# A change to a kernel

A Trainium2 kernel in Tile. Each change is traced through the code before it is run; then its result is given, and at the end why.

## The inputs

From the reference program:

~~~python
D_MODEL = 1024
BATCH = 1
SEQ = 1024
DEPTH = 1
DEC_BATCH = 1
DEC_SEQ = 32
PAST_LEN = 512
CHUNK = 64
Q_BLOCK = 128
H_A = 8
NOPE = 64
ROPE = 32
DV = 64
Q_RANK = 384
KV_RANK = 256
ROPE_BASE = 10000.0
H_B = 8
D_HB = 64
D_FF = 2816
CONV_W = 3
EPS = 1e-6
NEG = -1e30
MLA_SCALE = (NOPE + ROPE) ** -0.5
SB_SCALE = D_HB ** -0.5
IN_SPLITS = [int(v) for v in np.cumsum([Q_RANK, KV_RANK, ROPE, H_B * D_HB, H_B * D_HB, H_B * D_HB, D_MODEL])]
N_IN = Q_RANK + KV_RANK + ROPE + 3 * H_B * D_HB + 2 * D_MODEL
kernel_name = "mla_stickbreaking_gated_hybrid_streaming_step"
_drawn_inputs = setup_inputs
def setup_inputs(seed: int = 0) -> dict:
    key = jax.random.key(seed)
    ks = iter(jax.random.split(key, 40))
    nrm = lambda shape, s=1.0: jax.random.normal(next(ks), shape, jnp.float32) * s
    gain = lambda n: 1.0 + nrm((DEPTH, n), 0.05)
    L = DEPTH
    return {
        "x_prompt": nrm((BATCH, SEQ, D_MODEL)),
        "x_sample": nrm((DEC_BATCH, DEC_SEQ, D_MODEL)),
        "cache_mla_ckv": nrm((L, DEC_BATCH, PAST_LEN, KV_RANK)),
        "cache_mla_krope": nrm((L, DEC_BATCH, PAST_LEN, ROPE)),
        "cache_sb_k": nrm((L, DEC_BATCH, PAST_LEN, H_B, D_HB)),
        "cache_sb_v": nrm((L, DEC_BATCH, PAST_LEN, H_B, D_HB)),
        "state_ffn_conv": nrm((L, DEC_BATCH, CONV_W - 1, 2 * D_FF)),
        "c_prompt": nrm((BATCH, D_MODEL)),
        "c_sample": nrm((DEC_BATCH, D_MODEL)),
        "w_ada": nrm((L, D_MODEL, 6 * D_MODEL), D_MODEL ** -0.5),
        "b_ada": nrm((L, 6 * D_MODEL), 0.01),
        "g_pre_mix": gain(D_MODEL),
        "g_post_mix": gain(D_MODEL),
        "g_pre_ffn": gain(D_MODEL),
        "g_post_ffn": gain(D_MODEL),
        "w_in": nrm((L, D_MODEL, N_IN), D_MODEL ** -0.5),
        "g_q_lat": gain(Q_RANK),
        "w_uq": nrm((L, Q_RANK, H_A * (NOPE + ROPE)), Q_RANK ** -0.5),
        "g_kv_lat": gain(KV_RANK),
        "w_uk": nrm((L, KV_RANK, H_A * NOPE), KV_RANK ** -0.5),
        "w_uv": nrm((L, KV_RANK, H_A * DV), KV_RANK ** -0.5),
        "w_proj_a": nrm((L, H_A * DV, D_MODEL), (H_A * DV) ** -0.5),
        "w_proj_b": nrm((L, H_B * D_HB, D_MODEL), (H_B * D_HB) ** -0.5),
        "w_out": nrm((L, D_MODEL, D_MODEL), D_MODEL ** -0.5),
        "w_up": nrm((L, D_MODEL, 2 * D_FF), D_MODEL ** -0.5),
        "conv_w": nrm((L, CONV_W, 2 * D_FF), CONV_W ** -0.5),
        "conv_b": nrm((L, 2 * D_FF), 0.01),
        "w_down": nrm((L, D_FF, D_MODEL), D_FF ** -0.5),
    }
def setup_inputs(seed=0):
    import zlib
    import numpy as np
    out = dict(_drawn_inputs(seed))
    spreads = {}
    factors = {'cache_mla_krope': 2.693, 'b_ada': 3.413, 'g_q_lat': 8.0, 'conv_b': 8.0}
    for name, (base, spread) in spreads.items():
        noise = np.random.default_rng([zlib.crc32(name.encode()), seed]).standard_normal(out[name].shape)
        drawn = base * np.exp(spread * noise) if base else spread * noise
        out[name] = __import__('jax').numpy.asarray(drawn.astype(out[name].dtype))
    for name, factor in factors.items():
        out[name] = (out[name] * factor).astype(out[name].dtype)
    return out
~~~

## The kernel

This version passes the check below. Parts that the changes do not touch are left out, as marked.

~~~python
import numpy as np
from contextlib import ExitStack
from itertools import chain, cycle
import concourse.bass as bass
import concourse.tile as tile
from concourse import mybir
F32 = mybir.dt.float32
F32R = mybir.dt.float32r
BF16 = mybir.dt.bfloat16
AF = mybir.ActivationFunctionType
ALU = mybir.AluOpType
AX = mybir.AxisListType
PSUM = bass.MemoryType.PSUM
DRAM = bass.MemoryType.DRAM
P = 128
D = 1024
KT = 8
TP = 1024
TS = 32
T = TP + TS
# ... lines 21 to 24 left out
FF = 2816
NCH = FF // P
# ... lines 27 to 33 left out
HC = 528
UT = 1060
PARTS = ((0, 0, 96), (96, 80, 16), (112, 64, 16))
class K:
# ... lines 38 to 44 left out
    BUFS = {"A": 5, "Q": 3, "big": 3, "o": 2, "QZ": 1, "t": 5, "mh": 4, "ml": 4, "dh": 3, "dl": 3, "ada": 1, "G": 1, "Gs": 1, "xs": 1, "jk": 1, "s": 3, "pv": 1, "tr": 2, "mm": 2, "KSm": 1, "VSm": 1, "ObH": 1, "ObL": 1}
    def tl(self, pool, shape, dt=F32, tag=None, bufs=None):
        return pool.tile(shape, dt, tag=tag, name=self.nm(tag or "t"), bufs=bufs or self.BUFS.get(tag))
# ... lines 48 to 51 left out
    def lo(self, out, full, hi):
        return self.nc.vector.tensor_tensor(out, full, hi.bitcast(F32), ALU.subtract)
    def mm3(self, ps, lh, ll, rh, rl, start, stop):
# ... lines 55 to 57 left out
        self.pe = m(ps, ll, rh, start=False, stop=stop).ins
# ... lines 59 to 65 left out
    def wsplit(self, raw, n=1024):
        h = self.tl(self.W, [P, 1024], F32R, "wh")
        l = self.tl(self.W, [P, 1024], F32R, "wl")
        self.hi(h[:, :n], raw[:, :n])
        self.lo(l[:, :n], raw[:, :n], h[:, :n])
        return h, l
# ... lines 72 to 197 left out
    def ada_half(self, hf, wp, tp):
        nc, a = self.nc, self.a
        acc = self.tl(tp, [P, 256], F32, f"ada{hf}")
        ps = self.bank("s")
        for k in range(KT):
            last = hf == 1 and k >= KT - 2
            w = self.tl(*((self.W, [P, 1024]) if last else (wp, [P, 2 * 512])), F32, "wr").rearrange("p (v n) -> p v n", v=2)
            nc.sync.dma_start(w, a["w_ada"][0, k * P : (k + 1) * P].rearrange("p (v h n) -> p v h n", v=6, h=2)[:, 0:2, hf])
# ... lines 206 to 213 left out
        for c in range(2):
            k = slice(4 * hf + c, 4 * hf + 4, 2)
# ... lines 216 to 218 left out
        self.gain(self.g1, 1, 0, 4 * hf, 4)
    def norm_T(self, t0, xs, g, sv, tp, k0=0, k1=KT):
        nc = self.nc
        if t0 < 8:
            n = len(xs) * P
            m = 512 // n
            c = slice(t0 * P, t0 * P + n)
            for k in range(k0, k1, m):
                tr = self.bank("tr")
                f = self.tl(tp, [P, 512], F32, "hf").rearrange("p (k c) -> p k c", k=m)
                for e in range(m):
                    kc = slice((k + e) * P, (k + e) * P + P)
                    for j, x in enumerate(xs):
# ... lines 232 to 242 left out
        else:
            tr = self.bank("tr")
            for c in range(2):
                nc.tensor.transpose(tr[:, c * P : c * P + P], xs[0][:, c * P : c * P + P], self.idt)
            f = self.tl(tp, [P, 512], F32, "hf")[:, :256].rearrange("p (k t) -> p k t", t=TS)
# ... lines 248 to 253 left out
            self.lo(l, f, h)
    def quarters(self, dst, src, eng=None):
        for j in range(4):
            c = slice(j * 256, j * 256 + 256)
            if dst.shape[0] == P:
                (eng or self.nc.sync).dma_start(dst[32 * j : 32 * j + 32], src[:, c])
            else:
                eng.dma_start(dst[:, c], src[32 * j : 32 * j + 32])
    def rstd_s(self, f, tp):
        nc = self.nc
        junk = self.tl(tp, [P, 512], F32, "hf")[:, :256]
# ... lines 265 to 277 left out
    def stage_h(self):
# ... lines 279 to 281 left out
        with self.tc.tile_pool(name="st_h", bufs=2, reuse_waits="tile") as tp, self.tc.tile_pool(name="wada", bufs=8, reuse_waits="tile") as wp:
# ... lines 283 to 289 left out
            def norm(t, hf):
                self.norm_T(t, xts[t : t + 4] if t < 8 else [xs], self.g1, 0, tp, 4 * hf, 4 * hf + 4)
# ... lines 292 to 304 left out
            xs = self.tl(tp, [P, 256], F32, "xs")
            self.quarters(xs, a["x_sample"][0], nc.gpsimd)
            nc.gpsimd.dma_start(self.sel, a["k_sel"])
            self.ada_half(1, wp, tp)
            nc.vector.tensor_scalar(xs, xs, self.rstd_s(xs, tp), None, ALU.mult)
# ... lines 310 to 313 left out
    def mtile(self, wh, wl, xh, xl, blocks, nk, tags="mm"):
# ... lines 315 to 322 left out
    def w_in_tile(self, c0):
# ... lines 324 to 326 left out
        h, l = self.wsplit(raw)
# ... lines 328 to 338 left out
    def sb_pair(self, p):
# ... lines 340 to 343 left out
        wh, wl = self.w_in_tile(q0)
# ... lines 345 to 358 left out
        wh, wl = self.w_in_tile(k0)
# ... lines 360 to 364 left out
        self.lo(KLe[0:64, s], kf[0:64, s], KHe[0:64, s])
        self.lo(KLo[64:128, s], kf[64:128, s], KHo[64:128, s])
# ... lines 367 to 369 left out
        def ev_out(name, after=None):
# ... lines 371 to 385 left out
        wh, wl = self.w_in_tile(v0)
# ... lines 387 to 410 left out
    ORDER = """
# ... lines 412 to 417 left out
        k3.0a d3.0a f1 a3.1a x3.0b T2.1 E3.0a V2.2 D h2.1 c3.0b T2.0 e3.1a S3.1b h2.0 f1 v2.1 l3.1a f1 v2.0
        a3.1b f1 x3.1a W f1 d3.0b V2.1 c3.1a G V2.0 E3.0b f1 o2 S4.0 w e3.1b f1 a4.0 f1 l3.1b f1 p2 e4.0 k3.1a
        d3.1a l4.0 f2 x3.1b E3.1a f1 x4.0 c3.1b f1 S4.1 G T3.3 c4.0 a4.1 T3.2 h3.3 d3.1b f1 e4.1 v3.3 h3.2 f1
        d4.0 f1 E3.1b v3.2 S5.0 l4.1 f1 E4.0 x4.1 a5.0 V3.3 c4.1 e5.0 V3.2 l5.0 d4.1 T3.1 E4.1 x5.0 T3.0 h3.1 f1
        c5.0 h3.0 S5.1 S6.0a v3.1 a5.1 f1 v3.0 a6.0a T4.0 e5.1 f1 d5.0 h4.0 V3.1 E5.0 v4.0 f1 l5.1 V3.0 G x5.1
        S6.0b e6.0a f1 o3 c5.1 a6.0b f1 l6.0a e6.0b f1 p3 l6.0b d5.1 f2 x6.0b E5.1 V4.0 x6.0a D f1 o4 c6.0a
# ... lines 424 to 428 left out
        E7.1a f1 D c7.1b f2 T7.3 d7.1b T7.2 h7.3 f1 E7.1b v7.3 f1 h7.2 f1 v7.2 f1 G V7.3 Q T7.1 V7.2 h7.1 f1
        v7.1 T7.0 f1 h7.0 f1 v7.0 V7.1 f2 V7.0 f1 o7 f1 p7 f2 G f7 G
# ... lines 431 to 434 left out
        tiles, banks, seen = {}, {}, {}
# ... lines 436 to 478 left out
    def sums(self, V, out, tiles):
        nc, turned, pv, res = self.nc, {}, {}, {}
        def do(k, x, h, u):
# ... lines 482 to 488 left out
            elif k == "v":
                tr, ph, pl = turned[x]
                self.lo(pl[:, c0:], tr[:, c0:], ph[:, c0:])
# ... lines 492 to 544 left out
    ORDER_A = """
# ... lines 546 to 548 left out
        h1.0 v1.1 f2 v1.0 f M3.0b V1.1 G M3.1a V1.0 T2.2 m3.0 o1 T2.1 E3.0a p1 f h2.2 f h2.1 v2.2 f E3.0b S3.1b
        v2.1 V2.2 s3.0 M3.1b T2.0 R3.0 V2.1 m3.1 c3.0 S4.0a h2.0 f M4.0a E3.1a f v2.0 f G f E3.1b S4.0b s3.1
        R3.1 V2.0 C3.1 S4.1a o2 M4.0b f p2 T3.3 m4.0 M4.1a G T3.2 E4.0a f h3.3 f h3.2 v3.3 f E4.0b S4.1b v3.2
        V3.3 s4.0 M4.1b T3.1 R4.0 V3.2 m4.1 c4.0 S5.0a h3.1 T3.0 M5.0a f E4.1a v3.1 f I f2 V3.1 S5.0b G i h3.0
        f2 E4.1b f G f v3.0 x s4.1 S5.1a M5.0b R4.1 m5.0 V3.0 C4.1 E5.0a x E5.0b M5.1a x o3 s5.0 p3 T4.3 R5.0
# ... lines 554 to 559 left out
    ORDER_L = """
# ... lines 561 to 563 left out
        r V1.1 v1.0 f C2.1 W f M3.0b V1.0 T2.2 w o1 T2.1 h2.2 p1 f m3.0 h2.1 M3.1a f q f v2.2 G f E3.0a v2.1
        T2.0 E3.0b V2.2 r h2.0 Y s3.0 R3.0 c3.0 v2.0 V2.1 Y V2.0 Y f o2 f2 p2 Y f2 G f Y q S3.1b G r S4.0a M3.1b
        Y M4.0a f Y m3.1 f E3.1a f Y f E3.1b S4.0b G s3.1 Y f R3.1 M4.0b f C3.1 Y m4.0 E4.0a T3.3 Y T3.2 E4.0b Y
# ... lines 567 to 575 left out
        tiles, banks, stats = {}, {}, {}
# ... lines 577 to 711 left out
    def gates(self, ms):
# ... lines 713 to 734 left out
        def do(kind):
# ... lines 736 to 747 left out
            else:
                self.lo(w[0][1], raw.pop(0), w[0][0])
# ... lines 750 to 814 left out
    def stage_lat(self):
# ... lines 816 to 837 left out
        def ckv_out():
            for k in range(2):
                self.hi(self.CPh[k], fc[k][:, :TP])
                self.lo(self.CPl[k], fc[k][:, :TP], self.CPh[k])
# ... lines 842 to 862 left out
        for c in range(2):
            for d0, s0, n in ((32 * c, 0, 32), (64 + 32 * c, 16, 16), (80 + 32 * c, 0, 16)):
                self.hi(hv[:, :, d0 : d0 + n], rv[:, :, s0 : s0 + n])
                self.lo(lv[:, :, d0 : d0 + n], rv[:, :, s0 : s0 + n], hv[:, :, d0 : d0 + n])
# ... lines 867 to 917 left out
    def stage_mla(self):
# ... lines 919 to 927 left out
        def expansion(p, banks="mm"):
# ... lines 929 to 943 left out
            def low():
                for d0, s0, n in PARTS:
                    self.lo(w[3][:, :, :, d0 : d0 + n], rq[:, :, :, s0 : s0 + n], w[2][:, :, :, d0 : d0 + n])
                self.lo(w[1][:, 768:1024], raw[:, 576:832], w[0][:, 768:1024])
# ... lines 948 to 962 left out
            def q_low():
                QL.append(self.tl(O, [P, T], F32R, "QL")[:, :TP])
                self.lo(QL[-1], qf[len(QL) - 1][:, :TP], QH[len(QL) - 1])
# ... lines 966 to 983 left out
            def k_low():
                ps, e, c = kb[k_done[1]]
                k_done[1] += 1
                self.lo(KLs[e][0:64, c], ps, KHs[e][0:64, c])
# ... lines 988 to 991 left out
        def values(hf, raw, gt):
            h, l = self.split_to(AB[1 - hf], raw, 512)
            Vs = [self.tl(O, [P, 2 * T], F32R, "V")[:, : 16 * P].rearrange("r (t h d) -> r t h d", t=8, h=2)
                  for _ in range(2)]
            for t in range(0, 8, 2):
# ... lines 997 to 1003 left out
                for q in range(2):
                    self.hi(Vs[q][:, t : t + 2, :, 0:64], pv[:, :, q])
                    self.lo(Vs[q][:, t : t + 2, :, 64:128], pv[:, :, q], Vs[q][:, t : t + 2, :, 0:64])
            return Vs
        AB = [[self.tl(self.W, [P, 1024], F32R, g) for g in ("wh", "wl")] for _ in range(2)]
        load_values = lambda hf: self.wload([(0, 512, a["w_uv"][0, :, hf * 256 : hf * 256 + 256]
# ... lines 1010 to 1021 left out
        self.lo(KLs[0][64:128], self.KRp[64:128], KHs[0][64:128])
# ... lines 1023 to 1030 left out
        for p in range(4):
# ... lines 1032 to 1054 left out
            if p == 3:
                v = self.tl(O, [P, 2 * T], F32R, "V")
                o3 = v[:, :T], v[:, T:]
                def split(o, r, c):
                    self.hi(o3[0][r, c], o[r])
                    yield
                    self.lo(o3[1][r, c], o[r], o3[0][r, c])
# ... lines 1062 to 1105 left out
        for k in ks:
# ... lines 1107 to 1109 left out
            self.lo(self.xl[k], f, self.xh[k])
# ... lines 1111 to 1121 left out
        with self.tc.issue_after(self.exp.ins):
# ... lines 1123 to 1126 left out
    def mla_sample_keys(self, M):
# ... lines 1128 to 1133 left out
        for k in range(2):
# ... lines 1135 to 1138 left out
            self.lo(C[1][k], tr, C[0][k])
        new = self.CN.rearrange("p (k c) -> p k c", k=2)
        self.hi(N[0], new)
        self.lo(N[1], new, N[0])
# ... lines 1143 to 1221 left out
    def split_proj(self, raw):
        return [x[:, :512].rearrange("p (k c) -> p k c", k=4) for x in self.wsplit(raw, 512)]
    def split_to(self, w, raw, n=1024):
        self.hi(w[0][:, :n], raw[:, :n])
        self.lo(w[1][:, :n], raw[:, :n], w[0][:, :n])
        return w
    def proj_b(self, M, AB):
# ... lines 1229 to 1232 left out
        def operands():
            h = done[0] // 6
            ob[:] = [self.tl(M, [P, 4, HC], F32R, g) for g in ("ObH", "ObL")]
            for k in range(4):
# ... lines 1237 to 1239 left out
                self.lo(ob[1][:, k], f, ob[0][:, k])
# ... lines 1241 to 1250 left out
        def low():
            x = raw.pop(0)
            self.lo(w[-1][1], x[:, : w[-1][1].shape[-1]], w[-1][0])
# ... lines 1254 to 1272 left out
    def natural(self, facc, lhs, ws, first, done=None, sample=None, tiles=range(8)):
# ... lines 1274 to 1286 left out
        for t in tiles:
            for h in range(2):
# ... lines 1289 to 1293 left out
                else:
                    self.added[h] = nc.vector.tensor_tensor(facc[t][:, hs], facc[t][:, hs], ps, ALU.add).ins
                if done:
                    done(t, h)
                if (t, h) == (1, 0) and done:
                    sample()
    def natural_s(self, facc, lhs, ws, first, done=None):
        nc = self.nc
        ps = self.bank("pv")
        mm = [(x, w) for x, wl in zip(lhs, ws) for w in wl]
        for i, (x, w) in enumerate(mm):
            for j in range(4):
                nc.tensor.matmul(ps[32 * j : 32 * j + 32, :256], x, w[:, j * 256 : j * 256 + 256],
                                 start=i == 0, stop=i == len(mm) - 1)
        if first:
            nc.scalar.copy(facc[8], ps[:, :256])
        else:
            nc.vector.tensor_tensor(facc[8], facc[8], ps[:, :256], ALU.add)
        if done:
            done(8)
    def new_facc(self, pool):
        return [pool.tile([P, D] if t < 8 else [P, 256], F32, name=self.nm("facc")) for t in range(9)]
    def dsplit(self, pool, raw, tags="dh dl"):
        h, l = (self.tl(pool, [P, D], F32R, g) for g in tags.split())
        self.hi(h, raw)
        self.lo(l, raw, h)
        return h, l
    def gate_rows(self, i, gname, G, Gs, tmp, tmps):
        nc, g = self.nc, self.a[gname][0]
        nc.sync.dma_start(G, self.gtd[i, 0].partition_broadcast(P))
        nc.sync.dma_start(tmp, g.partition_broadcast(P))
        nc.vector.tensor_tensor(G, G, tmp, ALU.mult)
        for j in range(4):
            r, c = slice(32 * j, 32 * j + 32), slice(256 * j, 256 * j + 256)
            nc.sync.dma_start(Gs[r], self.gtd[i, 1, c].partition_broadcast(32))
            nc.sync.dma_start(tmps[r], g[c].partition_broadcast(32))
        nc.vector.tensor_tensor(Gs, Gs, tmps, ALU.mult)
    def post(self, f, rs, G, x, eng=None):
        nc = self.nc
        nc.vector.scalar_tensor_tensor(f, f, rs, G, ALU.mult, ALU.mult)
        (eng or nc.vector).tensor_tensor(f, f, x, ALU.add)
    def stage_merge(self):
        nc, a = self.nc, self.a
        E = self.E = self.tc.alloc_tile_pool(name="acc", bufs=1, reuse_waits="tile")
        facc = self.facc = self.new_facc(E)
        E3 = self.E3 = self.tc.alloc_tile_pool(name="work", bufs=2, reuse_waits="tile")
        m0 = [self.tl(E3, [P, T], F32R, g) for g in ("mh", "ml")]
        X = self.tc.alloc_tile_pool(name="m3", bufs=1, side="right", reuse_waits="tile")
        xh, xl = self.xh, self.xl
        lhs, lhs_s, ws = [], [], []
        def drop(n):
            del lhs[:n], lhs_s[:n], ws[:n]
        def nat_s(n, first=False, done=None):
            b = lambda x: x.bitcast(F32)
            self.natural_s(facc, lhs_s[:n], [(b(h), b(l)) for h, l in ws[:n]], first, done)
        def nat(n, first=False, done=None):
            if not done:
                nat_s(n, first)
            self.natural(facc, lhs[:n], ws[:n], first, done, lambda: nat_s(n, first, done))
            drop(n)
        for m in range(KT):
            mc = slice(m * P, (m + 1) * P)
            h, l, banks = self.pa.pop(0) if self.pa else (*self.split_proj(self.w_proj_a(m) if m > 2 else self.w2), [])
            gs = []
            for s in (0, 1):
                g = self.tl(E3, [P, UW], F32, "t")[:, :T]
                nc.sync.dma_start(g, self.gd[8 * s + m])
                nc.scalar.activation(g, g, AF.Sigmoid)
                gs.append(g)
            mh, ml = m0 if m == 0 else [self.tl(X if m == 3 else E3, [P, T], F32R, g, m == 3) for g in ("mh", "ml")]
            ga, gb = gs
            pb = self.tl(E3, [P, UW], F32, "t")[:, :T]
            nc.sync.dma_start(pb, self.pbd[m])
            nc.vector.tensor_tensor(gb, gb, pb, ALU.mult)
            blks = self.BLK[::-1] if banks else self.BLK
            for (c0, n), ps in zip(blks, banks):
                self.mm3(ps[:, :n], h[:, 3], l[:, 3], xh[3][:, c0 : c0 + n], xl[3][:, c0 : c0 + n], False, True)
            banks = [(*b, ps) for b, ps in zip(blks, banks)]
            for c0, n, ps in chain(banks, self.mtile(h, l, xh, xl, blks[len(banks) :], 4, {1: "tr", 2: "tr mm mm"}.get(m, "mm tr"))):
                c = slice(c0, c0 + n)
# ... lines 1374 to 1380 stand in the diff
            lhs_s.append(ms)
            raw = self.tl(self.W, [P, D], F32, "wr")
            nc.sync.dma_start(raw, a["w_out"][0, mc])
            ws.append(self.dsplit(E3, raw, "dh dl" if m % 4 < 3 else "dr dr"))
            if m == 2:
                with self.tc.issue_after(self.pe):
                    nat(2, True)
            elif m in (4, 6):
                self.natural(facc, lhs[:2], ws[:2], False, tiles=range(2 * m - 8, 2 * m - 4))
                if m == 6:
                    nat_s(2, False)
                    drop(2)
        X.release()
        self.Op.release()
        H = self.Hp = self.tc.alloc_tile_pool(name="h2", bufs=1, side="right", reuse_waits="tile")
        self.B1h, self.B1l, self.B2h, self.B2l = (H.tile([P, 4, HC], F32R, name=self.nm("B")) for _ in range(4))
        Fp = self.Fp = self.tc.alloc_tile_pool(name="h2f", bufs=1, side="right", reuse_waits="tile")
        self.f2 = Fp.tile([P, KT, HC], F32, name="f2")
        G = self.tl(E3, [P, UW], F32, "t")[:, :D]
        tmp = self.tl(E3, [P, UW], F32, "t")[:, :D]
# ... lines 1401 to 1406 stand in the diff
            del xn[:2]
            for k in (0, 4):
                with self.tc.issue_after(self.last):
                    self.norm_2(t0, x, E3, k, k + 4)
                yield
        def done(t, h=1):
            f = facc[t]
            if self.turn2:
                if next(self.turn2, self) is self:
                    self.turn2 = None
# ... lines 1417 to 1423 stand in the diff
                self.norm_2(8, [xs], E3)
# ... lines 1425 to 1431 stand in the diff
                if t > 2 and t % 2:
                    self.turn2 = turned(t - 3)
            if t == 7:
                first = ((self.B1h, self.B1l), (self.B2h, self.B2l))
                turn = self.turn2
                self.first = [self.up_half(self.up_set[0], first, ("mm", "mm"), lambda b, i: i and next(turn, None))]
                resid(7)
                turn = turned(6)
                self.first.append(self.up_half(self.up_set[1], first, ("s", "s"), lambda b, i: b + i == 1 and next(turn)))
        def resid(t):
            f = facc[t]
            x = self.tl(E3, [P, UW], F32, "t")[:, :D]
            nc.sync.dma_start(x, a["x_prompt"][0, t * P : (t + 1) * P])
            self.post(f, rs[t], G, x, None)
            nc.sync.dma_start(self.x1d[t], f)
            r = self.rstd(self.sumsq(f, P, E3, "jk", 512), D, P)
            if t < 6:
                self.hi(x, f, r)
            else:
                nc.vector.tensor_scalar(x, f, r, None, ALU.mult)
            xn.append(x)
        nat(4, False, done)
        E3.release()
        E.release()
    def norm_2(self, t0, xs, tp, k0=0, k1=KT):
        nc, g = self.nc, self.g2
        if t0 < 8:
            c = (t0 % 4) * P
            cs = slice(c, c + 256)
            for k in range(k0, k1, 2):
                tr = self.bank("tr")
                f = self.tl(tp, [P, 512], F32, "hf").rearrange("p (k c) -> p k c", k=2) if t0 < 4 else self.f2[:, k : k + 2, cs]
                for e in range(2):
                    kc = slice((k + e) * P, (k + e) * P + P)
                    for j, x in enumerate(xs):
                        o = e * 256 + j * P
                        nc.tensor.transpose(tr[:, o : o + P], x[:, kc], self.idt)
                for e in range(2):
                    b, sc, x = self.adaT[:, 3, k + e, 0:1], g[:, k + e, 0:1], tr[:, e * 256 : e * 256 + 256]
                    if t0 == 6 and e:
                        nc.vector.tensor_scalar(f[:, e], x, sc, b, ALU.mult, ALU.add)
                    else:
                        nc.scalar.activation(f[:, e], x, AF.Identity, bias=b, scale=sc)
                if t0 < 4:
                    h, l = (x[:, k % 4 : k % 4 + 2, cs] for x in ((self.B1h, self.B1l) if k < 4 else (self.B2h, self.B2l)))
                    nc.vector.tensor_copy(h, f)
                    self.lo(l, f, h)
        else:
            tr = self.bank("tr")
            for c in range(2):
                nc.tensor.transpose(tr[:, c * P : c * P + P], xs[0][:, c * P : c * P + P], self.idt)
            f = self.tl(tp, [P, 512], F32, "hf")[:, :256].rearrange("p (k t) -> p k t", t=TS)
            for k in range(KT):
                j, c = k // 2, k % 2
                nc.scalar.activation(f[:, k], tr[:, c * P + 32 * j : c * P + 32 * j + 32],
                                     AF.Identity, bias=self.adaT[:, 3, k, 1:2], scale=g[:, k, 1:2])
            for k, h, l in ((0, self.B1h, self.B1l), (4, self.B2h, self.B2l)):
                x, h, l = f[:, k : k + 4, 0:16], h[:, :, 512:HC], l[:, :, 512:HC]
                nc.vector.tensor_copy(h, x)
                self.lo(l, x, h)
            nc.vector.tensor_copy(self.f2[:, :, 512:HC], f[:, :, 16:32])
    def w_up(self, cc, raw=None):
        if raw is None:
            raw = self.tl(self.W, [P, 1024], F32, "wr")
        self.nc.sync.dma_start(raw.rearrange("p (k c) -> p k c", k=8),
                               self.a["w_up"][0, :, cc * P : cc * P + P].rearrange("(k p) c -> p k c", p=P))
        return raw
    HB = ((0, 256), (256, 272))
    def part(self, s, i):
        return [x[:, 512 * i : 512 * i + 512].rearrange("p (k c) -> p k c", k=4) for x in s]
    def prod(self, ps, blk, w, x, first):
        m = self.nc.tensor.matmul
        c0, n = self.HB[blk]
        c = slice(c0, c0 + n)
        for k in range(4):
            m(ps[:, :n], w[0][:, k], x[0][:, k, c], start=first and k == 0, stop=False, skip_group_check=True)
            m(ps[:, :n], w[0][:, k], x[1][:, k, c], start=False, stop=False, skip_group_check=True)
            i = m(ps[:, :n], w[1][:, k], x[0][:, k, c], start=False, stop=k == 3, skip_group_check=True)
        return i.ins
    def up_half(self, w, xs, tags, then=None):
        banks = [self.bank(g) for g in tags]
        for b, ps in enumerate(banks):
            for i, x in enumerate(xs):
# ... lines 1515 to 1518 left out
    def up_first(self, xt, yt):
        A = self.up_set.pop(0)
        X, Y = [self.bank(xt) for _ in range(2)], [self.bank(g) for g in yt]
# ... lines 1522 to 1525 left out
    def stage_up(self):
# ... lines 1527 to 1529 left out
        f2, B1h, B1l, B2h, B2l = self.f2, self.B1h, self.B1l, self.B2h, self.B2l
        T4, B4, T2, T1, T3 = ([FT.tile([P, 4, HC], F32R, name=self.nm("T")) for _ in range(2)] for _ in range(5))
        bufs = {"u": 5, "S": 2, "q1": 1, "q2": 1, "q3": 1, "wh": 1, "wl": 1, "gs": 4}
        add = nc.vector.tensor_tensor
        def tl(shape, dt, tag):
            return F.tile(shape, dt, tag=tag, name=self.nm(tag), bufs=bufs[tag])
        self.ftl = tl
        self.B = ((B1h, B1l), (B2h, B2l), T2, T1, T3, T4, B4)
        self.gdn = self.dr.tile([NCH // 2, P, 7 * 512], F32, name="gdn")
        self.n_set = 2
        def split(raw, n=1024):
            self.n_set += 1
            if self.n_set % 3 == 0:
                h, l = (tl([P, 1024], F32R, g) for g in ("wh", "wl"))
                self.hi(h[:, :n], raw[:, :n])
                self.lo(l[:, :n], raw[:, :n], h[:, :n])
                return h, l
            return self.wsplit(raw, n)
# ... lines 1548 to 1561 left out
        def up(ch):
# ... lines 1563 to 1567 left out
            ra = self.w_up(ch)
            self.up_set.append(split(ra))
            X, Y = self.up_first(("mm", "tr")[ch % 2], ("s", "s"))
# ... lines 1571 to 1578 left out
            rb = self.w_up(NCH + ch)
# ... lines 1580 to 1598 left out
            ub = row(NCH + ch)
# ... lines 1600 to 1614 left out
        def finish(ch, ua, ub):
            ys = []
            for i, (u, cc) in enumerate(((ua, ch), (ub, NCH + ch))):
# ... lines 1618 to 1632 left out
            gs = tl([P, TS], F32, "gs") if ch < NCH - 1 else self.Rp.tile([P, TS], F32, name=self.nm("gs"))
# ... lines 1634 to 1654 left out
        b12, b22 = f2[:, 0:4], f2[:, 4:8]
        fl = lambda x: x.bitcast(F32)
        def both(d, c, x):
            self.hi(d[0][:, :, c], x)
            self.lo(d[1][:, :, c], x, d[0][:, :, c])
# ... lines 1660 to 1692 left out
        wa, wb = self.up_set
        self.up_set = []
        with self.tc.high_priority():
            va = split(self.w_up(1))
        ua, ub = row(0), row(NCH)
# ... lines 1698 to 1704 left out
        vb = split(self.w_up(NCH + 1))
        sums1()
        evac(ub, 1, self.up_half(wb, B12, ("mm", "mm")))
        ud = row(NCH + 1)
# ... lines 1709 to 1726 left out
        for ch in range(3, NCH):
# ... lines 1728 to 1738 left out
    def down_s(self):
        nc, a = self.nc, self.a
        for ch, gs in self.gs:
# ... lines 1742 to 1745 left out
            for j in range(4):
                nc.tensor.matmul(self.ds[32 * j : 32 * j + 32, :256], gs, w[:, j * 256 : j * 256 + 256],
                                 start=ch == 0, stop=ch == NCH - 1, skip_group_check=True)
        self.gs.clear()
    def stage_down(self):
        nc, a, tl = self.nc, self.a, self.ftl
        self.FT.release()
        G2 = self.tc.alloc_tile_pool(name="down", bufs=1, reuse_waits="tile")
        NJ = NCH // 2
        steps = [(j, min(2, NJ - j)) for j in range(0, NJ, 2)]
        g2 = lambda shape, dt=F32: G2.tile(shape, dt, name=self.nm("d"))
        slots = []
# ... lines 1758 to 1768 left out
        wr = g2([P, D])
# ... lines 1770 to 1778 left out
        def put(x, i=None):
# ... lines 1780 to 1785 left out
            self.lo(l, x, h)
            return h, l
        def gates(s, j, n):
# ... lines 1789 to 1791 left out
            return [y.rearrange("p (k c) -> p k c", c=512) for y in self.wsplit(x, n * 512)]
# ... lines 1793 to 1810 left out
        X = [self.bank(g) for g in ("mm", "mm", "tr", "tr")]
# ... lines 1812 to 1815 left out
        xs, st, G, tmp = (tok() for _ in range(4))
# ... lines 1817 to 1826 left out
        self.sample_out([xs[:, c : c + 256] for c in range(0, 1024, 256)])
# ... lines 1828 to 1884 left out
        for t in range(4):
            for k0, n in ((0, 8), (8, 3)):
# ... lines 1887 to 1889 left out
                gh, gl = (y.rearrange("p (k c) -> p k c", c=P) for y in self.wsplit(x, n * P))
# ... lines 1891 to 1899 left out
    def sample_out(self, tiles):
        nc, a = self.nc, self.a
        g = a["g_post_ffn"][0]
        Gs, tmp, xs, f = tiles
# ... lines 1904 to 1909 left out
        nc.sync.dma_start(xs, self.x1s)
# ... lines 1911 to 1917 left out
        nc.vector.tensor_tensor(f, f, xs, ALU.add)
        self.quarters(a["y_s"][0], f, nc.gpsimd)
# ... lines 1920 to 1932 left out
_INS = ["x_prompt", "x_sample", "cache_mla_ckv", "cache_mla_krope", "cache_sb_k", "cache_sb_v", "state_ffn_conv",
        "c_prompt", "c_sample", "w_ada", "b_ada", "g_pre_mix", "g_post_mix", "g_pre_ffn", "g_post_ffn", "w_in",
        "g_q_lat", "w_uq", "g_kv_lat", "w_uk", "w_uv", "w_proj_a", "w_proj_b", "w_out", "w_up", "conv_w", "conv_b",
# ... lines 1936 to 1973 left out
~~~

## The check

Each version is built for the chip and then run in the instruction-level simulator with its race detector on. The run must end, and the outputs must be finite and agree with the reference within bounds. A version can fail by a data race, a semaphore race, a deadlock, NaN or inf, wrong values, a read of memory that it has not written, or a refusal by the build. The simulator fills memory that was never written with NaN and refuses most reads of bytes that still belong to an earlier tile. Tile gives a tile its slot at its first write; tiles of one tag take their slots in the order in which the code first writes them, while other ready work may be reordered; a deadlock over slots is found when the kernel is built. The race detector takes semaphore waits and drains, with what follows from them, as order. Queue order serves between TensorE's matmuls and transposes, except in the row-tile case below; on another engine it does not order a compute instruction's write after an earlier compute instruction's read, whatever the distance. It also counts as data races, when nothing orders them, two engines on one PSUM bank and 32-partition quadrant, reads included; two matmuls from different row tiles of one tiling mode into one bank and quadrant; and two Pool instructions in which different Q7 cores both read or both write the same 16 partitions, the cores being counted from each operand's start partition. A wait on an engine's compute instruction covers its earlier compute instructions. Most reads of SBUF or PSUM bytes last written under another tensor's name are refused, padding included.

## Change 1, to the kernel above

~~~diff
--- before.py
+++ after.py
@@ -1374,7 +1374,7 @@
                 nc.vector.tensor_tensor(ga[:, c], ps[:, :n], ga[:, c], ALU.mult)
             nc.vector.tensor_tensor(ga, ga, gb, ALU.add)
             self.hi(mh, ga)
-            self.lo(ml, ga, mh)
+            ml_ins = self.lo(ml, ga, mh).ins
             ms = self.tl(E3, [P, TS], F32, "gs")
             nc.vector.tensor_copy(ms, ga[:, TP:T])
             lhs.append((mh, ml))
@@ -1401,6 +1401,7 @@
         Gs = self.tl(E3, [P, 256], F32, "Gs")
         xs, tmps = (self.tl(E3, [P, 512], F32, g)[:, :256] for g in ("jk", "hf"))
         self.gate_rows(0, "g_post_mix", G, Gs, tmp, tmps)
+        self.quarters(xs, a["x_sample"][0])
         xn, rs, self.turn2 = [], [], None
         def turned(t0):
             x = xn[:2]
@@ -1417,7 +1418,6 @@
             if h == 0:
                 return
             if t == 8:
-                self.quarters(xs, a["x_sample"][0])
                 self.post(f, self.rstd_s(f, E3), Gs, xs)
                 nc.gpsimd.dma_start(self.x1s, f)
                 nc.vector.tensor_scalar(xs, f, self.rstd_s(f, E3), None, ALU.mult)
@@ -1425,7 +1425,8 @@
                 return
             rs.append(self.rstd(self.sumsq(f, P, E3, "jk", 512), D, P))
             if t == 1:
-                self.up_set = [self.wsplit(self.w_up(0)), self.wsplit(self.w_up(NCH))]
+                with self.tc.issue_after(ml_ins):
+                    self.up_set = [self.wsplit(self.w_up(0)), self.wsplit(self.w_up(NCH))]
             if t:
                 with self.tc.issue_after(self.added[1]):
                     resid(t - 1)
~~~

### Trace

1. The diff, hunk by hunk.
- Hunk 1: `self.lo(ml, ga, mh)` now keeps its instruction as `ml_ins`. No operand changes; after the loop `ml_ins` is the VectorE subtract of m = 7.
- Hunk 2: `self.quarters(xs, a["x_sample"][0])` is added after `gate_rows`. Four sync-queue DMAs write `xs`, pool E3, tag "jk".
- Hunk 3: the same call leaves the `t == 8` branch of `done`.
- Hunk 4: the two `wsplit(w_up(..))` calls at t = 1 go under `issue_after(ml_ins)`. Pool W, tags "wr", "wh", "wl".

2. Hunk 1. `lo` has `return self.nc.vector.tensor_tensor(...)`, and `.ins` is taken from the same builder in `self.added[h] = nc.vector.tensor_tensor(...).ins`. The attribute exists. `ml_ins` is a local of `stage_merge`, bound before `done` is called, so the closure sees it.

3. Hunk 2, legality and bytes. `xs` is `[P, 512]` cut to `[:, :256]`, so `dst.shape[0] == P` and `eng` is None: `nc.sync.dma_start(dst[32*j : 32*j+32], src[:, c])`. j = 0 writes partitions 0-31 from columns 0-255, j = 2 partitions 64-95 from 512-767, j = 3 partitions 96-127 from 768-1023. All of `xs[:, :256]` is written, fp32 to fp32, before `post` reads it. The data are those of the old call.

4. Hunk 2, slots. `BUFS` holds `"jk": 1`, and `tl` passes `bufs=bufs or self.BUFS.get(tag)`, so "jk" has one slot in E3. A tile takes its slot at its first write. That write is now ahead of `nat(4, False, done)`. Who else asks for "jk" in E3? `self.sumsq(f, P, E3, "jk", 512)` in `done` and in `resid`.

5. The body of `sumsq` is left out. The printed call passes pool E3, tag "jk" and width 512, which match the `[P, 512]` shape of `xs` under that tag. The argument below takes these as the scratch tile that `sumsq` writes.

6. Order of the calls in `natural`, with `done` set so that `nat` skips the early `nat_s`:
- (0,0): `done(0,0)` returns at `if h == 0`.
- (0,1): `rs.append(self.rstd(self.sumsq(f, P, E3, "jk", 512), D, P))`, scratch J0.
- (1,0): `done` returns, then `sample()` runs `natural_s`, then `done(8)` with h = 1.
- (1,1): `sumsq` J1, the weight split, `resid(0)` with J2.
- (7,1): `sumsq`, `resid(6)`, `resid(7)`.

7. Slot order before: J0, `xs` (first written inside `done(8)`), J1, J2. Each was released before the next was needed. Slot order after: `xs`, J0, J1, J2. So J0 now waits for the release of `xs`.

8. When is `xs` released? After its last accessor: `self.post(f, ..., Gs, xs)` reads it, `tensor_scalar(xs, f, ...)` rewrites it, and `self.norm_2(8, [xs], E3)` reads it with two TensorE transposes. All of these come after J0 in the code. Since ready work may be reordered, this alone is no cycle; the question is whether that chain needs J0 by data, slot or manual edge.

9. Data: `done(8)` needs `facc[8]`, from bank "pv" and `lhs_s`, `ws`; `Gs` from `gate_rows`; `adaT` and `g2`. It does not read `rs[0]`. No data edge from J0.

10. Slots. `rstd_s` takes scratch from "hf" (`junk = self.tl(tp, [P, 512], F32, "hf")`), two slots by the pool's `bufs=2`. Order: `tmps`, two junks, then `f` of `norm_2(8)`; `tmps` is freed after the `Gs` product, and J0 is not among them. Bank "tr": `done(8)` holds the first `norm_2` call, since `turned` is only set for t > 2. Bank "pv" has one slot, its earlier user ending with the add at m = 6. No printed slot edge from J0.

11. The small statistic tiles are the remaining path. `sumsq` and `rstd` return tiles for t = 0, written only after J0 has its slot. The tiles inside `rstd_s` come later in the code. If they share a tag with those of t = 0, same-tag first-write order puts them behind J0, and the chain J0, statistic, `rstd_s`, `post`, release of `xs`, J0 closes. Those lines are left out, as is the middle of `natural`, so no such edge is shown.

12. Does stalling J0 block other work that `done(8)` needs? The matmuls and adds of (0,1) and (1,0) do not read J0's result; `rs[0]` is first read in `resid(0)`, traced after `done(8)`. Manual edges: `issue_after(self.added[1])` wraps `resid` only. J0 can run after the sample chain, and the order `xs`, J0, J1 stays acyclic on the printed lines.

13. Hunk 4. The block traces DMAs, `hi` and `lo`. Only instructions on VectorE get the edge to `ml_ins`. `ml_ins` depends on `ga` and `mh` of m = 7 and on an "ml" slot, four of them plus X's for m = 3; it needs nothing from the W tiles written at t = 1, which come later in their tags. The edge points backwards in code order and removes no wait.

14. Hunk 3 removes no ordering: Tile still places `post` behind the four DMAs through the read-after-write on `xs`, and J0's write behind the release of `xs`.

15. Weighing. The riskiest new access is the early write of `xs` into the single "jk" slot, which inverts it with J0. The printed lines show no edge from J0 to `self.norm_2(8, [xs], E3)`, the last reader, and `rstd_s` uses "hf". A build-time deadlock through unprinted statistic tags or queue order is the real alternative. The forecast is a pass, with moderate confidence.

Verdict before the run: it passes the check (chance of passing: 55 in 100).

### Result

The version deadlocked.

~~~text
DeadlockException: Deadlock detected!
Tile jk_1993_11292 (needed by I-11294, InstActivation from kernel.py::83) is waiting for a slot of tag 'jk' of pool 'work' (bufs=1); all of that tag's slots are held by jk_1988_11236.
Tile wr_2165_12391 (needed by I-12392, InstDMACopy from kernel.py::1497) is waiting for a slot of tag 'wr' of pool 'w' (bufs=2); all of that tag's slots are held by wr_2137_11982, wr_2150_12133.
Tile wh_2151_12135 (needed by I-12137, InstActivation from kernel.py::51) is waiting for a slot of tag 'wh' of pool 'w' (bufs=2); all of that tag's slots are held by wh_2018_11403, wh_2021_11409.
Tile t_2075_11645 (needed by I-11646, InstDMACopy from kernel.py::1445) is waiting for a slot of tag 't' of pool 'work' (bufs=5); all of that tag's slots are held by t_1985_11233, t_2023_11413, t_2034_11461, t_2045_11509, t_2064_11597.
If the tiles on a line above must be live at the same time, raise bufs= for their tag or give some of them another tag.
  line 1971, in kernel: with tile.TileContext(nc) as tc:
~~~

## Trying a fix

Steps 7 and 11: jk_1993, likely J0, waits for jk_1988, likely `xs`; the early `quarters` set it off, and statistic tiles likely close the cycle. The repair needs early storage outside "jk"; tag "t" has five slots and adds no space, whereas a second "jk" slot would.

~~~diff
--- before.py
+++ after.py
@@ -1400,5 +1400,6 @@
         tmp = self.tl(E3, [P, UW], F32, "t")[:, :D]
         Gs = self.tl(E3, [P, 256], F32, "Gs")
-        xs, tmps = (self.tl(E3, [P, 512], F32, g)[:, :256] for g in ("jk", "hf"))
+        xs = self.tl(E3, [P, UW], F32, "t")[:, :256]
+        tmps = self.tl(E3, [P, 512], F32, "hf")[:, :256]
         self.gate_rows(0, "g_post_mix", G, Gs, tmp, tmps)
         self.quarters(xs, a["x_sample"][0])
~~~

J0 no longer queues behind `xs`, so the t = 0 statistics can be written before the sample chain. Tag "t" now first writes G, tmp, `xs`, then the `resid` tiles; tmp is freed by `gate_rows` and `xs` by `norm_2(8)`, which needs no `resid` tile. The five slots and the pool size stay. The risks are an unprinted edge that ties the sample chain to a later "t" tile, and a fault in hunk 4 that the deadlock hid; both look small. Chance of passing: 86 in 100.

The patched version passed the check.

The pass confirms that taking `xs` out of tag "jk" cures the deadlock; the patched version was not run on a chip. The statistic tiles that "likely close the cycle" remain a guess at left-out lines, and hunk 4 was not tested alone. The early load stays, but it now waits for a "t" slot behind tiles of m = 7, and `xs` holds one of five until `norm_2(8)`.

## Why change 1 failed

The deciding rule is Tile's allocation at first write: as stated with the check, a tile takes its slot at its first write and tiles of one tag are first written in code order; and a slot returns only after the holder's last use. With `"jk": 1`, a hoisted first write therefore puts each later request for the tag behind the whole life of the hoisted tile.

Before the change, the load inside `t == 8` placed `xs` after the t = 0 scratch, so the release of `xs` could depend on anything made at t = 0 without a cycle.

This is an allocation failure, not a checker's objection.

On a chip. The build stops while the instructions are being ordered, so no program exists and nothing reaches a chip.

The trace in hindsight. Steps 4 and 7 found the inversion: "Slot order after: `xs`, J0, J1, J2." Step 11 named a possible cycle. Step 12 then went wrong: "J0 can run after the sample chain, and the order `xs`, J0, J1 stays acyclic on the printed lines." Its first half is false. It assumed that `done(8)` could reach the last reader of `xs` without J0 or anything that waits for J0, although two `rstd_s` calls lie on that chain and step 11 had left their independence open. Step 15 turned that open question into a pass.

The printed code gave one "jk" slot, a holder released only after `self.norm_2(8, [xs], E3)`, and a same-tag request at (0,1) between write and release. That was enough to rank a slot deadlock first.

To carry over. When a change hoists the first write of a tile, list the requests for its tag that the write now overtakes. With `bufs=1` each of them must wait for the hoisted tile's last use; with more slots one may have to wait once the other slots are held. Where one must wait, a slot deadlock follows if the chain to the release needs it, so check that chain.
